# A change to a kernel

A Trainium2 kernel in raw Bass. Each change is traced through the code before it is run; then its result is given, and at the end why.

## The inputs

From the reference program:

~~~python
D_MODEL = 2048
BATCH = 1
SEQ = 512
DEPTH = 2
GRID_W = 64
HEAD_DIM = 128
A_HEADS = 8
A_KV_HEADS = 2
B_HEADS = 4
B_Q_LORA = 512
B_KV_LORA = 256
B_NOPE = 128
B_ROPE = 64
B_V = 128
C_HEADS = 4
WIN_ROWS = 8
WIN_COLS = 16
D_MIX = A_HEADS * HEAD_DIM + B_HEADS * B_V + C_HEADS * HEAD_DIM
Q_BLOCK = 128
ROPE_THETA = 10000.0
NORM_EPS = 1e-6
IN_SPLITS = (
    A_HEADS * HEAD_DIM,
    A_KV_HEADS * HEAD_DIM,
    A_KV_HEADS * HEAD_DIM,
    A_HEADS * HEAD_DIM,
    B_Q_LORA,
    B_KV_LORA,
    B_ROPE,
    B_HEADS * B_V,
    C_HEADS * HEAD_DIM,
    C_HEADS * HEAD_DIM,
    C_HEADS * HEAD_DIM,
    C_HEADS * HEAD_DIM,
)
D_IN = sum(IN_SPLITS)
D_MIX_2 = D_MODEL
EPS = 1e-6
SWA_HEAD_DIM = 64
SWA_HEADS = D_MIX_2 // 2 // SWA_HEAD_DIM
SWA_KV_HEADS = 4
SWA_GROUP = SWA_HEADS // SWA_KV_HEADS
SWA_WIDTH = SWA_HEADS * SWA_HEAD_DIM
SWA_KV_WIDTH = SWA_KV_HEADS * SWA_HEAD_DIM
WINDOW = 128
ROT_DIM = SWA_HEAD_DIM // 4
ROPE_THETA_2 = 500000.0
SG_GROUPS = 8
def setup_inputs(seed=0):
    out = dict(first_inputs(seed))
    for name, value in second_inputs(seed + 1).items():
        if name != "x":
            out[name + "_2"] = value
    return out
def setup_inputs(seed=0):
    import zlib
    import numpy as np
    out = dict(_drawn_inputs(seed))
    spreads = {}
    factors = {'b_mod_2': 4.894,
     'g_post_2': 4.7,
     'swa_sinks_2': 37.338,
     'sg_b_2': 4.845,
     'sg_ln_g_2': 8.0,
     'sg_ln_b_2': 47.18,
     'gla_b_gate_2': 6.691,
     'gla_norm_g_2': 5.774}
    for name, (base, spread) in spreads.items():
        noise = np.random.default_rng([zlib.crc32(name.encode()), seed]).standard_normal(out[name].shape)
        drawn = base * np.exp(spread * noise) if base else spread * noise
        out[name] = __import__('jax').numpy.asarray(drawn.astype(out[name].dtype))
    for name, factor in factors.items():
        out[name] = (out[name] * factor).astype(out[name].dtype)
    return out
~~~

## The kernel

This version passes the check below. Parts that the changes do not touch are left out, as marked.

~~~python
from contextlib import ExitStack
import numpy as np
import concourse.bass as bass
from concourse import mybir
F32 = mybir.dt.float32
F32R = mybir.dt.float32r
I32 = mybir.dt.int32
ALU = mybir.AluOpType
ACT = mybir.ActivationFunctionType
AX = mybir.AxisListType
P = 128
SEQ = 512
TT = SEQ // P
DM = 2048
KC = DM // P
PW = 512
# ... lines 17 to 19 left out
NIN, NIN2 = 12, 11
NINS = NIN, NIN2
NP, NP2 = NIN + NOUT, NIN2 + NOUT
# ... lines 23 to 42 left out
G_H, G_DK, G_DV, G_RANK, CHUNK = 4, 64, 128, 16, 64
PAIRS = S_H // 2 * TT
LEVELS = 6
# ... lines 46 to 48 left out
class Count:
    def __init__(self, sem, per, credit=0):
        self.sem, self.per, self.credit = sem, per, credit
        self.made = 0
    def at(self, blk, l, n):
        return l * self.per[blk] + (self.credit + n + (2 * self.per[0] if blk else 0))
# ... lines 55 to 87 left out
    same = u // CHUNK == t // CHUNK
    sums = np.zeros((P, LEVELS + 2, P), np.float32)
    masks = np.zeros((P, LEVELS + 2, P), np.float32)
    for n in range(LEVELS):
        half = CHUNK >> (n + 1)
        m = t // (2 * half) * (2 * half) + half - 1
        sums[:, n, :] = ((u > m) & (u <= t)) | ((u > t) & (u <= m))
        masks[:, n, :] = (u // (2 * half) == t // (2 * half)) & (u // half % 2 == 0) & (t // half % 2 == 1)
    sums[:, CUM, :] = same & (u <= t)
    sums[:, TAIL, :] = same & (u > t)
    masks[:, LEVELS, :] = u == t
    masks[:, LEVELS + 1, :] = u <= t
    sums /= 16.0
    return band, inv, sums, masks
def build(nc, io, only_first=False):
    with ExitStack() as ctx:
        base = -(-nc.sbuf_base // 64) * 64
        arena_bytes = 212800 // 64 * 64 - 64
        assert base + arena_bytes <= nc.sbuf_usable_end
        place = [base]
        sb_at = {}
        def sb(name, shape, dt=F32, at=None):
            size = int(np.prod(shape[1:])) * 4
            offset = place[0] if at is None else at
            t = nc.alloc_sbuf_tensor_at(name, shape, dt, offset=offset, align_bytes=4)
            if at is None:
                sb_at[name] = offset
                place[0] += size
                assert place[0] <= base + arena_bytes, (name, place[0] - base)
            return t
        ht_at = place[0]
        act_hi = sb("act_hi", [P, KC, SEQ], F32R)
        act_lo = sb("act_lo", [P, KC, SEQ], F32R)
        late = sb("late", [P, 2 * KC * SEQ], at=ht_at)
        Y = sb("Y", [P, TT, DM])
        stage = sb("stage", [P, RS, 2, PW])
        whi = sb("whi", [P, RH, 2, PW], F32R)
# ... lines 125 to 133 stand in the diff
        gmask = sb("gmask", [P, GRID_W])
        rows = sb("rows", [P, P])
        cols = sb("cols", [P, 96])
        csil = sb("csil", [P, KC])
        ctmp = sb("ctmp", [P, KC])
        ones = sb("ones", [P, 2])
        ss = sb("ss", [P, 64])
        rs = sb("rs", [P, 64])
        nv = sb("nv", [P, 3, 64])
        rsq = sb("rsq", [P, TT, A_H])
        nmx = sb("nmx", [P, 4, 2])
# ... lines 145 to 150 stand in the diff
        rtmp = sb("rtmp", [P, 6, TT, ROT // 2], at=wmod_at + 1344)
        pos_i = sb("pos_i", [P, TT], I32, at=wmod_at + 2112)
        pos_f = sb("pos_f", [P, TT], at=wmod_at + 2128)
        freq = sb("freq", [P, ROT // 2], at=wmod_at + 2144)
        bias_c = sb("bias_c", [P, SG_G], at=wmod_at + 2176)
        bnst = sb("bnst", [P, TT, 6], at=wmod_at + 2208)
        mv = sb("mv", [P, TT, 2], at=wmod_at + 2304)
# ... lines 158 to 166 stand in the diff
            names = "abcd"[:len(shape)]
            v = of[:, first:first + size]
            if len(shape) == 1:
                return v
            return v.rearrange(f"p ({' '.join(names)}) -> p {' '.join(names)}",
                               **{n: s for n, s in zip(names, shape)})
        xs = view(0, TT, DM)
        probs = view(PP, 4, SEQ)
        probsT = view(PP + 2048, 4, SEQ)
        tanh_tmp = view(ZT, 2, PW)
        rpb_pad = view(ZV, RPB_P)
        bank = [ctx.enter_context(nc.psum_tensor(f"bank{i}", [P, 512], F32)) for i in range(8)]
        LIN, JOB, OUTB, SCORE, TURN = bank[0:4], bank[0:2], bank[2:4], bank[4:6], bank[6:8]
        PAST = [bank[0:2], bank[6:8]]
        LEVEL = [bank[4:6], bank[0:2]]
        XP = bank[4:8]
        PAIR_SCORE, PAIR_TURN, PAIR_OUT, PAIR_JOB = [bank[2:4], bank[4:6]], bank[6], [bank[7], bank[1]], bank[0]
        MSUM = bank[7]
        SIDE = bank[4:6]
        rpb_dram = nc.dram_tensor("rpb_pad", (2 * C_H * RPB_R, RPB_P), F32, kind="Internal").ap()
        g_dram = nc.dram_tensor("rpb_tiles", (2, P, C_H, GM, GRID_W), F32, kind="Internal").ap()
        mod_dram = nc.dram_tensor("mod_rows", (2, 3 * DM), F32, kind="Internal").ap()
        x_dram = io["out"].rearrange("o (t p) d -> p (o t) d", p=P)
        x_in = io["x"].rearrange("o (t p) d -> p (o t) d", p=P)
        def sem(name):
            return ctx.enter_context(nc.semaphore(name))
        def count(name, per1, per2=None, credit=0):
            return Count(sem(name), (per1, per1 if per2 is None else per2), credit)
        boot_dma = sem("boot_dma")
        boot_rpb = sem("boot_rpb")
        boot_x = [sem(f"boot_x{t}") for t in range(TT)]
        boot_pool = sem("boot_pool")
        boot_pe = sem("boot_pe")
        boot_dve = sem("boot_dve")
        boot_act = sem("boot_act")
        g_built = count("g_built", 16 * 2 * C_H)
        w_landed = [count(f"w_landed{s}", 16 * NP * ND // RS, 16 * NP2 * ND // RS) for s in range(RS)]
        hi_done = count("hi_done", NP * ND, NP2 * ND)
        lo_done = count("lo_done", NP * ND, NP2 * ND, credit=RS)
        w_used = count("w_used", NP * (ND - 1), NP2 * (ND - 1), credit=RH - 1)
        lin_done = count("lin_done", NP * TT, NP2 * TT, credit=1)
        lin_free = [count(f"lin_free{t}", NP, NP2, credit=1) for t in range(TT)]
        xp_done = count("xp_done", 2 * KC)
        xp_hi = count("xp_hi", 2 * KC)
        xp_free = count("xp_free", 2 * KC, credit=4)
        J1, J2 = 46, 29
        job_done = count("job_done", J1, J2)
        job_ev = count("job_ev", J1, J2, credit=2)
        score_done = count("score_done", UNITS, PAIRS)
        max_done = count("max_done", UNITS, 2 * PAIRS)
        exp_done = count("exp_done", UNITS, PAIRS, credit=2)
        turn_done = count("turn_done", UNITS, PAIRS, credit=4)
        pt_done = count("pt_done", UNITS, PAIRS, credit=2)
        pv_done = count("pv_done", UNITS, PAIRS, credit=4)
        fin_done = count("fin_done", UNITS, PAIRS, credit=2)
        sq_done = count("sq_done", TT + TT * NOUT, TT + TT * NOUT)
        tanh_done = count("tanh_done", 16, 16)
        prep = count("prep", 15, 18, credit=TT)
        XS_READY, A_READY, BTM_READY, QPE_READY = 0, 8, 9, 10
        XNEW = 11
        small_in = count("small_in", 16 * 3, 16 * 6)
        a_in = count("a_in", 16 * 3, 0)
        b_in = count("b_in", 16 * 3, 0)
        g_in = count("g_in", 16 * 2, 0)
        S_READY, LA_READY, SG_READY, QC_READY, Y_READY = 8, 9, 10, 11, 13
        XNEW2 = 14
        boot2_dma = sem("boot2_dma")
        angles_done = count("angles_done", 0, 1)
        rot_done = count("rot_done", 0, 2)
        sink_in = count("sink_in", 0, 16)
        sg_in = count("sg_in", 0, 16 * 7)
        gla_in = count("gla_in", 0, 16 * 2)
        gelu_act = count("gelu_act", 0, 4)
        gelu_dve = count("gelu_dve", 0, 4)
        cg_in = count("cg_in", 0, 16)
        cg_hi = count("cg_hi", 0, 1)
        cg_lo = count("cg_lo", 0, 1)
        soft_dve = count("soft_dve", 0, 1)
        soft_act = count("soft_act", 0, 2)
        ajob_done = count("ajob_done", 0, 17)
        ajob_ev = count("ajob_ev", 0, 17, credit=2)
        ge_done = count("ge_done", 0, 2 + 2 * LEVELS)
        gt_done = count("gt_done", 0, 28)
        gte_done = count("gte_done", 0, 28)
        gs_done = count("gs_done", 0, 28)
        gm_done = count("gm_done", 0, 28)
        go_done = count("go_done", 0, TT)
        go_free = count("go_free", 0, 2 * TT)
        go_sq = count("go_sq", 0, TT)
# ... lines 256 to 263 stand in the diff
        dve_link = count("dve_link", DVE_LINKS1, DVE_LINKS2)
        aside = {}
        def apart(eng):
            if eng not in aside:
                aside[eng] = sem(f"aside{len(aside)}")
            eng.sem_inc(aside[eng], 1)
        block = ctx.enter_context(nc.Block())
        qT_c, kT_c, v_c = view(ZT, C_H, SEQ), view(ZK, C_H, SEQ), view(ZV, TT, PW)
        g_c = view(ZQ, C_H, GM, GRID_W)
        q_a, kv_a = view(ZQ, TT, A_H * HD), view(ZV, TT, 2 * A_KV * HD)
        qT_a, kT_a = view(ZT, 4, SEQ), view(ZK, A_KV, SEQ)
        cq_b, ckv_b = view(ZQ, TT, B_Q), view(ZV, TT, B_CKV_W)
        wuq, wukv = view(PP, 4, 768), view(ZK, 2, 1024)
        cos_b = view(PP + 3072, TT, B_ROPE)
        sin_b = view(PP + 3072 + TT * B_ROPE, TT, B_ROPE)
        cqT, ckvT = view(0, 4, SEQ, of=late), view(2048, 2, SEQ, of=late)
        kpT = view(3072, SEQ, of=late)
        qnT, qpT = view(3584, B_H, SEQ, of=late), view(5632, B_H, SEQ, of=late)
        knT, v_b = view(7680, B_H, SEQ, of=late), view(9728, TT, SEQ, of=late)
        qpe = view(11776, TT, B_H * B_ROPE, of=late)
        late_tmp = view(12800, 2, 1024, of=late)
        def ring_free(p, j):
            if j == RH - 1:
                return lin_done, p * TT
            return w_used, p * (ND - 1) + (j - RH + 1 if j >= RH else j - RH + 2)
        def tok(t):
            return slice(t * P, (t + 1) * P)
        def scores_c(h, t):
            return [(qT_c[:, h, tok(t)], kT_c[:, h, :])]
        def scores_a(h, t):
            return [(qT_a[:, h % 4, tok(t)], kT_a[:, h // 4, :])]
        def scores_b(h, t):
            return [(qnT[:, h, tok(t)], knT[:, h, :]), (qpT[0:B_ROPE, h, tok(t)], kpT[0:B_ROPE, :])]
        BR_C = dict(name="C", first=0, heads=C_H, scores=scores_c, v=lambda h, kt: v_c[:, kt, h * HD:(h + 1) * HD],
                    y=Y_C, j0=1)
        BR_A = dict(name="A", first=16, heads=A_H, scores=scores_a,
                    v=lambda h, kt: kv_a[:, kt, (A_KV + h // 4) * HD:(A_KV + h // 4 + 1) * HD], y=0, j0=9)
# ... lines 301 to 330 left out
        assert 1 + len(JOBS_C + JOBS_AK + JOBS_AQ + JOBS_B1 + JOBS_B2 + JOBS_B3) == J1
# ... lines 332 to 336 left out
        qT_p, kT_p = view(ZT, 4, SEQ), view(ZK, 2, SEQ)
# ... lines 338 to 350 left out
        qk_g, vv_g = view(ZV, TT, 2, G_H * G_DK), view(ZK, TT, G_H * G_DV)
# ... lines 352 to 354 left out
        lg, soft = view(ZK, TT * 256), view(ZK + 1024, TT * 256)
# ... lines 356 to 366 left out
        J_CG, J_GATE, J_SGT, J_SG = 11, 12, 14, 16
# ... lines 368 to 370 left out
        def _(sp):
            def double(blk, l, p, j, w, col, width=PW):
                sp.wait_ge(lo_done.sem, lo_done.at(blk, l, p * ND + j + 1 - RS))
                apart(sp)
                src = w[bass.ds(l, 1), 2 * j * P:(2 * j + 2) * P, bass.ds(col, width)]
                sp.dma_start(stage[:, j % RS, :, 0:width], src.rearrange("o (a p) n -> p (o a) n", p=P))\
# ... lines 377 to 383 left out
            def spread(dst, src, landed):
                sp.dma_start(dst, src.broadcast_to([P, src.shape[-1]])).then_inc(landed.sem, 16)
# ... lines 386 to 389 left out
            with sp.Fori(0, 2) as l:
                sp.dma_start(rows[0:KC, :], io["norm_pre"][bass.ds(l, 1), :].rearrange("o (k p) -> (o k) p", p=P))\
                  .then_inc(small_in.sem, 16)
                sp.dma_start(rows[KC:KC + 4, :], io["b_q_norm"][bass.ds(l, 1), :].rearrange("o (k p) -> (o k) p", p=P))\
                  .then_inc(small_in.sem, 16)
                sp.dma_start(rows[KC + 4:KC + 6, :], io["b_kv_norm"][bass.ds(l, 1), :].rearrange("o (k p) -> (o k) p", p=P))\
# ... lines 396 to 403 left out
                sp.dma_start(view(ZQ, C_H * GM * GRID_W),
                             g_dram[bass.ds(l, 1)].rearrange("o p h m k -> (o p) (h m k)")).then_inc(g_in.sem, 16)
# ... lines 406 to 412 left out
                for n, name in enumerate(("a_q_norm", "a_k_norm")):
                    src = io[name][bass.ds(l, 1), :]
                    sp.dma_start(view(PP + 2560 + n * HD, HD), src.broadcast_to([P, HD])).then_inc(a_in.sem, 16)
# ... lines 416 to 420 left out
                sp.dma_start(view(PP, 4, 768), io["b_w_uq"][bass.ds(l, 1)].rearrange("o (k p) n -> p (o k) n", p=P))\
                  .then_inc(b_in.sem, 16)
                sp.dma_start(view(ZK, 2, 1024), io["b_w_ukv"][bass.ds(l, 1)].rearrange("o (k p) n -> p (o k) n", p=P))\
# ... lines 424 to 428 left out
                out_panel(0, l, NIN, io["w_out"], 0, LEAD)
                sp.wait_ge(fin_done.sem, fin_done.at(0, l, UNITS))
                apart(sp)
                spread(view(ZT, DM), io["norm_post"][bass.ds(l, 1), :], gain_in)
                out_panel(0, l, NIN, io["w_out"], LEAD)
# ... lines 434 to 436 left out
                with sp.Fori(NIN + 1, NP) as p:
# ... lines 438 to 440 left out
            sp.wait_ge(mod_used.sem, mod_used.at(0, 2, 0))
# ... lines 442 to 448 left out
            def rows_in(first, src):
                n = src.shape[-1] // P
                sp.dma_start(rows[first:first + n, :], src.rearrange("o (k p) -> (o k) p", p=P)).then_inc(small_in.sem, 16)
            with sp.Fori(0, 2) as l:
                one = bass.ds(l, 1)
# ... lines 454 to 464 left out
                sp.dma_start(cgw[:, :, :], io["w_in_2"][one, :, CG0:CG0 + G_RANK].rearrange("o (k p) n -> p (o k) n", p=P))\
# ... lines 466 to 479 left out
                for half in range(2):
                    sp.dma_start(gate_w[half * G_RANK:(half + 1) * G_RANK, :],
# ... lines 482 to 498 left out
                spread(view(ZK, DM), io["g_post_2"][one, :], gain_in)
# ... lines 500 to 508 left out
        def _(pe):
            def panel(blk, l, p, width=PW, src=None, n0=0, row=None, between=None):
                if src is not None:
                    for k in range(4):
                        turns(blk, l, n0, k, src)
                for j in range(ND):
                    pe.wait_ge(lo_done.sem, lo_done.at(blk, l, p * ND + j + 1))
                    for a in range(2):
                        k = 2 * j + a
                        hi_w, lo_w = whi[:, j % RH, a, 0:width], wlo[:, j % RH, a, 0:width]
                        if src is not None:
                            pe.wait_ge(xp_free.sem, xp_free.at(blk, l, n0 + k + 1))
                            if k + 4 < KC:
                                turns(blk, l, n0, k + 4, src)
                        for t in range(TT):
                            if k == 0:
                                pe.wait_ge(lin_free[t].sem, lin_free[t].at(blk, l, p))
                            out = LIN[t][:, 0:width]
# ... lines 527 to 538 left out
            def turns(blk, l, n0, k, src):
                if src is Y and blk == 1 and k == Y_C // P:
                    pe.wait_ge(prep.sem, prep.at(1, l, Y_READY + 1))
                if src is xs and k % (KC // 2) == 0:
                    pe.wait_ge(prep.sem, prep.at(blk, l, XS_READY + (2 * k // KC + 1) * TT))
                pe.wait_ge(xp_free.sem, xp_free.at(blk, l, n0 + k + 1 - 4))
                for t in range(TT):
                    tr = pe.transpose(XP[k % 4][:, tok(t)], src[:, t, tok(k)], ident[:, :])
                tr.then_inc(xp_done.sem, 1)
            def job(blk, l, n, jb):
# ... lines 549 to 551 left out
                if kind == "turn":
                    for t, src in enumerate(parts):
                        mm = pe.transpose(JOB[n % 2][0:width, t * src.shape[0]:(t + 1) * src.shape[0]], src,
                                          ident[0:src.shape[0], 0:src.shape[0]])
# ... lines 556 to 595 left out
            def mod_row_sum(l, p):
                pe.wait_ge(mod_used.sem, mod_used.at(0, l, (p + 1) * KC))
                pe.wait_ge(mod_ev.sem, mod_ev.at(0, l, p))
                pe.matmul(MSUM[0:1, :], ones[:, 0:1], macc[:, :], start=True, stop=True).then_inc(mod_sum.sem, 1)
# ... lines 600 to 602 left out
            pe.sem_inc(w_used.sem, w_used.credit)
            pe.sem_inc(mod_sum.sem, mod_sum.credit)
            pe.sem_inc(lin_done.sem, lin_done.credit)
            pe.sem_inc(turn_done.sem, turn_done.credit)
            pe.sem_inc(pv_done.sem, pv_done.credit)
# ... lines 608 to 611 left out
            with pe.Fori(0, 2) as l:
# ... lines 613 to 616 left out
                panel(0, l, 0, src=xs)
# ... lines 618 to 644 left out
                banks_free(l, NIN)
# ... lines 646 to 662 left out
                panel(0, l, NIN, src=Y, n0=KC)
                apart(pe)
                panel(0, l, NIN + 1)
                with pe.Fori(NIN + 2, NP) as p:
                    panel(0, l, p, row=p - 5)
                mod_row_sum(l, NIN - 1)
# ... lines 669 to 726 left out
            def decay_sums(l, n, level, pr):
                ajob(l, n, [(gsum[:, level, :], la[:, 2 * pr + i, :], i * 256, 256) for i in range(2)])
            def level_turns(l, g, level, t):
# ... lines 730 to 734 left out
                for w in range(2):
                    for hp in range(2):
                        src = qk_g[:, t, w, tok(hp)] if level == LEVELS else qke[:, s % 2, t % 2, w, tok(hp)]
                        mm = pe.transpose(TURN[g % 2][:, tok(2 * w + hp)], src, ident[:, :])
# ... lines 739 to 751 left out
            def rank_sums(l, j):
# ... lines 753 to 755 left out
                for k in (2 * j, 2 * j + 1):
                    both = lambda: pe.matmul(out[0:2 * G_RANK, :], cgw_hl[:, k, :, :].rearrange("p a r -> p (a r)"),
# ... lines 758 to 760 left out
                    mm = pe.matmul(out[0:G_RANK, :], cgw_hl[:, k, 0, :], act_lo[:, k, :], start=False, stop=False)
                    if k == KC - 1:
                        both().then_inc(job_done.sem, 1)
            def gate_sums(l):
                pe.wait_ge(job_ev.sem, job_ev.at(1, l, J_CG + 1))
                pe.wait_ge(sg_in.sem, sg_in.at(1, l, 112))
                for pr in range(2):
                    apart(pe)
                    for i in range(2):
                        mm = pe.matmul(SIDE[(J_GATE + pr) % 2][:, i * 256:(i + 1) * 256], cgT[0:2 * G_RANK, tok(2 * pr + i)],
                                       gate_w[0:2 * G_RANK, :], start=True, stop=True)
# ... lines 772 to 791 left out
            def gla(l):
# ... lines 793 to 797 left out
                ajob(l, 4, [(la[:, t, tok(hp)], gsum[:, CUM, CHUNK - 1:P:CHUNK], hp * 8 + 2 * t, 2)
# ... lines 799 to 842 left out
            with pe.Fori(0, 2) as l:
# ... lines 844 to 847 left out
                panel(1, l, 0, src=xs)
# ... lines 849 to 861 left out
                panel(1, l, NIN2, src=Y, n0=KC)
# ... lines 863 to 866 left out
        def _(act):
# ... lines 868 to 891 left out
            def take_copy(dst, width=PW, blk=0):
                def go(l, p):
                    for t in (0, 2):
                        act.wait_ge(lin_done.sem, lin_done.at(blk, l, p * TT + t + 1))
                        act.activation(dst(t, p), LIN[t][:, 0:width], ACT.Copy).then_inc(lin_free[t].sem, 1)
                return go
            def take_queries(panel_of):
                def go(l, p):
                    for t in (0, 2):
                        act.wait_ge(lin_done.sem, lin_done.at(1, l, p * TT + t + 1))
                        act.activation(by_pairs(q_s[:, t, panel_of * PW:(panel_of + 1) * PW]),
                                       LIN[t][:, :].rearrange("p (g r d) -> p g r d", g=2, r=4), ACT.Copy)\
                           .then_inc(lin_free[t].sem, 1)
                return go
            def take_tanh(blk=0):
                def go(l, p):
                    for t in range(TT):
# ... lines 909 to 911 left out
                        act.activation(tanh_tmp[:, t % 2, :], LIN[t][:, :], ACT.Tanh, scale=0.5)\
                           .then_inc(tanh_done.sem, 1)
                return go
            def mod_row_out(l, p):
# ... lines 916 to 919 left out
                act.dma_start(mod_dram[bass.ds(l, 1), bass.ds(p * PW, PW)], mrow[:, :]).then_inc(mod_row.sem, 16)
            def in_panel(l, p, take, **kw):
                panel(0, l, p, take, **kw)
            def square_sums(blk, l):
                for t in range(TT):
# ... lines 925 to 928 left out
                    act.activation(xs[:, t, :], Y[:, t, :], ACT.Square, accum_out=ss[:, t:t + 1])\
# ... lines 930 to 953 left out
                act.activation(probs[:, u % 4, 0:w], SCORE[u % 2][:, 0:w], ACT.Exp, accum_out=sm[:, u % 4:u % 4 + 1], **kw)\
                   .then_inc(exp_done.sem, 1)
            def take_turn(blk, l, br, i):
                u = br["first"] + i
                act.wait_ge(turn_done.sem, turn_done.at(blk, l, u + 1))
                act.wait_ge(pv_done.sem, pv_done.at(blk, l, u + 1 - 4))
                w = P * len(range(TT))
                act.activation(probsT[:, u % 4, 0:w], TURN[u % 2][:, 0:w], ACT.Copy).then_inc(pt_done.sem, 1)
            def attention(blk, l, br):
                n = 4 * br["heads"]
                for i in range(n + 2):
                    if i >= 2:
                        take_turn(blk, l, br, i - 2)
                    if i < n:
                        exp(blk, l, br, i)
            def pair_exp(l, i):
                w = P * len(keys_of(i % 4))
                act.wait_ge(turn_done.sem, turn_done.at(1, l, i + 1 - 3))
                for e in range(2):
                    act.wait_ge(max_done.sem, max_done.at(1, l, 2 * i + e + 1))
                    ins = act.activation(probs_p[:, i % 3, e, SINK - w:SINK + 1], PAIR_SCORE[i % 2][e][:, SINK - w:SINK + 1],
                                         ACT.Exp, bias=nmx[:, i % 4, e:e + 1], scale=-1.0,
                                         accum_out=sums_s[:, i % 4, e:e + 1])
                ins.then_inc(exp_done.sem, 1)
            def pair_turned(l, i):
                w = 2 * P * len(keys_of(i % 4))
                act.wait_ge(turn_done.sem, turn_done.at(1, l, i + 1))
                act.wait_ge(pv_done.sem, pv_done.at(1, l, i + 1 - 4))
                act.activation(probsT_p[:, i % 4, 0:w], PAIR_TURN[:, 0:w], ACT.Copy).then_inc(pt_done.sem, 1)
            def swa(l):
                for i in range(PAIRS + 2):
                    if i >= 2:
                        pair_turned(l, i - 2)
                    if i < PAIRS:
                        pair_exp(l, i)
            def out_panel(blk, l, p, after, turned=None, row=None):
                panel(blk, l, p, None, after=after, turned=turned, row=row)
# ... lines 991 to 997 stand in the diff
            act.sem_inc(ajob_ev.sem, ajob_ev.credit)
            act.sem_inc(mod_row.sem, mod_row.credit)
            act.sem_inc(pt_done.sem, pt_done.credit)
            act.wait_ge(boot_pe, 1)
            act.activation(ctmp[:, :], JOB[0][:, 0:KC], ACT.Tanh, scale=0.5).then_inc(boot_act, 1)
            with act.Fori(0, 2) as l:
                square_sums(0, l)
                for j in range(LEAD):
                    split_hi(0, l, 0, j)
                act.wait_ge(job_ev.sem, job_ev.at(0, l, 1))
                in_panel(l, 0, take_copy(lambda t, p: view(0, TT, PW)[:, t, :]), turned=turned_hi(0, l, 0, cols))
                in_panel(l, 1, take_copy(lambda t, p: view(2048, TT, PW)[:, t, :]), row=0)
                in_panel(l, 2, take_copy(lambda t, p: v_c[:, t, :]), row=1)
                in_panel(l, 3, take_tanh(), row=2)
                attention(0, l, BR_C)
                with act.Fori(4, 6) as p:
                    in_panel(l, p, take_copy(lambda t, p: zone[:, bass.ds(ZQ + t * 1024 + (p - 4) * PW, PW)]), row=p - 1)
                in_panel(l, 6, take_copy(lambda t, p: kv_a[:, t, :]), row=5)
                in_panel(l, 7, take_tanh(), row=6)
                in_panel(l, 8, take_tanh())
                attention(0, l, BR_A)
                in_panel(l, 9, take_copy(lambda t, p: cq_b[:, t, :]), next_width=B_CKV_W)
                in_panel(l, 10, take_copy(lambda t, p: ckv_b[:, t, :], B_CKV_W), width=B_CKV_W, row=7)
                in_panel(l, 11, take_tanh(), row=8)
                attention(0, l, BR_B)
                out_panel(0, l, NIN, True, turned=turned_hi(0, l, KC, 0.5))
                out_panel(0, l, NIN + 1, True)
                out_panel(0, l, NIN + 2, True, row=9)
                out_panel(0, l, NP - 1, False, row=10)
                mod_row_out(l, NIN - 1)
            act.wait_ge(mod_row.sem, mod_row.at(0, 2, 0))
            def sines(l):
                def go(j):
                    if j == 5:
                        act.wait_ge(angles_done.sem, angles_done.at(1, l, 1))
                        act.activation(rot[:, 1, :, :], rtmp[:, 2, :, :], ACT.Sin).then_inc(rot_done.sem, 1)
                        act.activation(rot[:, 0, :, :], rtmp[:, 3, :, :], ACT.Sin).then_inc(rot_done.sem, 1)
                return go
            def gelu_between(l):
                def go(j):
# ... lines 1038 to 1044 left out
                    if j % 2 == 0:
                        act.activation(gelu_tmp, x.rearrange("p t n -> p (t n)"), ACT.Square).then_inc(gelu_act.sem, 1)
# ... lines 1047 to 1052 left out
            def rank_high(l):
                def go(j):
                    if j == 3:
                        act.wait_ge(cg_in.sem, cg_in.at(1, l, 16))
                        act.activation(cgw_hl[:, :, 0, :], cgw[:, :, :], ACT.Copy).then_inc(cg_hi.sem, 1)
# ... lines 1058 to 1088 left out
            with act.Fori(0, 2) as l:
# ... lines 1090 to 1094 left out
                panel(1, l, 1, take_queries(1), between=sines(l))
                panel(1, l, 2, take_copy(lambda t, p: kv_s[:, t, :], blk=1), between=rank_high(l))
                with act.Fori(3, 7) as p:
                    panel(1, l, p, take_tanh(1))
                act.wait_ge(sink_in.sem, sink_in.at(1, l, 16))
                swa(l)
                panel(1, l, 7, take_copy(lambda t, p: u_g[:, t, :], blk=1))
                panel(1, l, 8, take_copy(lambda t, p: v_g[:, t, :], blk=1), between=soft_between(l))
                panel(1, l, 9, take_copy(lambda t, p: view(ZV, TT, PW)[:, t, :], blk=1), between=gelu_between(l))
                panel(1, l, 10, take_copy(lambda t, p: vv_g[:, t, :], blk=1))
                gla(l)
                for t in range(TT):
                    act.wait_ge(go_done.sem, go_done.at(1, l, t + 1))
                    for e in range(2):
                        act.activation(og[:, t, :, :].rearrange("p (h e) v -> p e h v", e=2)[:, e, :, :],
                                       bank[2 * t + e][:, 0:256].rearrange("p (h v) -> p h v", h=2), ACT.Copy)                           .then_inc(go_free.sem, 1)
                high = turned_hi(1, l, KC, 0.5)
                def high_then_squares(k):
                    high(k)
                    if k == 2 * LEAD - 1:
                        for t in range(TT):
                            act.wait_ge(go_free.sem, go_free.at(1, l, 2 * t + 2))
                            act.activation(osq[:, t, :, :], og[:, t, :, :], ACT.Square).then_inc(go_sq.sem, 1)
                out_panel(1, l, NIN2, True, turned=high_then_squares)
                with act.Fori(NIN2 + 1, NP2 - 1) as p:
                    out_panel(1, l, p, True)
                out_panel(1, l, NP2 - 1, False)
            for t in range(TT):
                act.wait_ge(prep.sem, prep.at(1, 2, t + 1 - TT))
                act.dma_start(x_dram[:, t, :], Y[:, t, :]).then_inc(x_saved.sem, 16)
        @block.vector
        def _(dve):
            def split_lo(blk, l, p, j, width=PW):
                c = p * ND + j
                dve.wait_ge(hi_done.sem, hi_done.at(blk, l, c + 1))
                used, n = ring_free(p, j)
                dve.wait_ge(used.sem, used.at(blk, l, n))
# ... lines 1132 to 1149 stand in the diff
                    for k in range(2 * LEAD):
                        turned(k)
                for j in range(LEAD, ND):
                    split_lo(blk, l, p, j, width)
                    if turned:
                        turned(2 * j)
                        turned(2 * j + 1)
                    if between:
                        between(j)
                    if mod is not None:
                        mod_pair(l, mod, j - LEAD)
                for j in range(LEAD):
                    if after:
                        split_lo(blk, l, p + 1, j, next_width)
                    if mod is not None:
                        mod_pair(l, mod, ND - LEAD + j)
                if take:
                    take(l, p)
            def take_copy(dst, width=PW, blk=0):
                def go(l, p):
                    for t in (1, 3):
                        dve.wait_ge(lin_done.sem, lin_done.at(blk, l, p * TT + t + 1))
                        dve.tensor_copy(dst(t, p), LIN[t][:, 0:width]).then_inc(lin_free[t].sem, 1)
                return go
            def take_queries(panel_of):
                def go(l, p):
                    for t in (1, 3):
                        dve.wait_ge(lin_done.sem, lin_done.at(1, l, p * TT + t + 1))
                        dve.tensor_copy(by_pairs(q_s[:, t, panel_of * PW:(panel_of + 1) * PW]),
                                        LIN[t][:, :].rearrange("p (g r d) -> p g r d", g=2, r=4)).then_inc(lin_free[t].sem, 1)
                return go
            def take_gate(ycol, n, blk=0):
                def go(l, p):
                    for t in range(TT):
                        dve.wait_ge(tanh_done.sem, tanh_done.at(blk, l, n(p) * TT + t + 1))
                        dve.scalar_tensor_tensor(out=Y[:, t, bass.ds(ycol(p), PW)], in0=tanh_tmp[:, t % 2, :], scalar=1.0,
                                                 in1=LIN[t][:, :], op0=ALU.add, op1=ALU.mult)\
# ... lines 1187 to 1229 left out
            def take_job(blk, l, n, jb):
                kind, parts, width, dst, scale = jb
                dve.wait_ge(job_done.sem, job_done.at(blk, l, n + 1))
                if kind == "turn":
                    src = JOB[n % 2][0:width, 0:sum(s.shape[0] for s in parts)]
                else:
                    src = JOB[n % 2][:, 0:width]
                if isinstance(scale, float) and scale == 1.0:
                    dve.tensor_copy(dst, src).then_inc(job_ev.sem, 1)
                else:
                    dve.tensor_scalar(dst, src, scale, None, ALU.mult).then_inc(job_ev.sem, 1)
# ... lines 1241 to 1274 left out
            def out_panel(blk, l, p, after, between=None, turned=None, mod=None):
                panel(blk, l, p, None, after=after, between=between, turned=turned, mod=mod)
                for t in range(TT):
                    dve.wait_ge(sq_done.sem, sq_done.at(blk, l, TT + (p - NINS[blk]) * TT + t + 1))
                    dve.tensor_tensor(Y[:, t, bass.ds((p - NINS[blk]) * PW, PW)], LIN[t][:, :],
                                      zone[:, bass.ds(ZT + (p - NINS[blk]) * PW, PW)], ALU.mult).then_inc(lin_free[t].sem, 1)
# ... lines 1281 to 1347 left out
            def b_between(l):
                junk = view(ZT + 1024, PW)
                def go(j):
                    if j == 2:
                        for t in range(TT):
                            dve.wait_ge(lin_free[t].sem, lin_free[t].at(0, l, 11))
                        for t in range(TT):
                            for x, o in ((cq_b[:, t, :], 0), (ckv_b[:, t, 0:B_KV], TT)):
                                dve.tensor_tensor_reduce(junk[:, 0:x.shape[-1]], x, x, float(B_Q // x.shape[-1]), 0.0,
# ... lines 1357 to 1371 left out
            dve.sem_inc(lo_done.sem, lo_done.credit)
            for c in lin_free:
                dve.sem_inc(c.sem, c.credit)
            for c in (xp_free, job_ev, fin_done, prep):
                dve.sem_inc(c.sem, c.credit)
            dve.wait_ge(boot_act, 1)
            dve.scalar_tensor_tensor(out=csil[:, :], in0=ctmp[:, :], scalar=1.0, in1=JOB[0][:, 0:KC],
                                     op0=ALU.add, op1=ALU.mult).then_inc(boot_dve, 1)
            dve.wait_ge(boot_dve, 1)
            dve.tensor_scalar(csil[:, :], csil[:, :], 0.5, None, ALU.mult).then_inc(boot_dve, 1)
            with dve.Fori(0, 2) as l:
# ... lines 1383 to 1404 left out
                with dve.Fori(4, 6) as p:
                    panel(0, l, p, take_copy(lambda t, p: zone[:, bass.ds(ZQ + t * 1024 + (p - 4) * PW, PW)]), mod=p)
# ... lines 1407 to 1441 left out
                out_panel(0, l, NIN, True, gain_landed, turned=turned_lo(0, l, KC, 0.5))
                with dve.Fori(NIN + 1, NP - 1) as p:
                    out_panel(0, l, p, True, mod=p - 4)
                out_panel(0, l, NP - 1, False, mod=NIN - 1)
                residual(0, l)
                assert dve_link.made == DVE_LINKS1, dve_link.made
# ... lines 1448 to 1541 left out
            def gelu_between(l):
                def go(j):
# ... lines 1544 to 1548 left out
                    if j == 2:
                        dve.wait_ge(soft_act.sem, soft_act.at(1, l, 2))
                        dve.scalar_tensor_tensor(out=la[:, :, :].rearrange("p t n -> p (t n)"), in0=lg, scalar=0.0, in1=soft,
# ... lines 1552 to 1612 left out
            def spatial(l, n):
                dve.wait_ge(job_done.sem, job_done.at(1, l, J_SG + n + 1))
                for i in range(2):
                    g = 2 * n + i
                    tmp = view(PP + (n % 2) * PW + i * 256, TT, SG_C)
                    src = SIDE[(J_SG + n) % 2][:, i * 256:(i + 1) * 256].rearrange("p (t c) -> p t c", t=TT)
                    ins = dve.scalar_tensor_tensor(out=tmp, in0=src, scalar=bias_c[:, g:g + 1],
# ... lines 1620 to 1630 left out
            def rank_low(l):
                def go(j):
                    if j == 5:
                        dve.wait_ge(cg_hi.sem, cg_hi.at(1, l, 1))
                        dve.tensor_tensor(cgw_hl[:, :, 1, :], cgw[:, :, :], cgw_hl[:, :, 0, :].bitcast(F32), ALU.subtract)\
                           .then_inc(cg_lo.sem, 1)
                return go
            def gates_between(l):
                def go(j):
                    if j == 2:
                        dve.wait_ge(job_done.sem, job_done.at(1, l, J_CG + 1))
                        dve.tensor_copy(cgT[0:2 * G_RANK, :], SIDE[J_CG % 2][0:2 * G_RANK, :]).then_inc(job_ev.sem, 1)
# ... lines 1643 to 1732 left out
            with dve.Fori(0, 2) as l:
# ... lines 1734 to 1755 left out
                dve.wait_ge(dve_link.sem, dve_link.now(1, l))
                swa(l)
                panel(1, l, 7, take_copy(lambda t, p: u_g[:, t, :], blk=1))
                panel(1, l, 8, take_copy(lambda t, p: v_g[:, t, :], blk=1), between=gates_between(l))
                panel(1, l, 9, take_copy(lambda t, p: view(ZV, TT, PW)[:, t, :], blk=1), between=gelu_between(l))
                panel(1, l, 10, take_copy(lambda t, p: vv_g[:, t, :], blk=1), between=norm_between(l))
                for t in range(TT):
                    dve.wait_ge(lin_free[t].sem, lin_free[t].at(1, l, NIN2))
                gla(l)
                def gains(j):
                    if j == 2:
                        gla_roots(l)
                    elif j in (3, 4):
                        gla_gated(l, (2 * j - 6, 2 * j - 5))
                    if j == ND - 1:
                        g = view(ZT, DM)
                        dve.wait_ge(gain_in.sem, gain_in.at(1, l, 48))
                        dve.tensor_tensor(g, g, view(ZV, DM), ALU.add).then_inc(dve_link.next(), 1)
                        dve.wait_ge(dve_link.sem, dve_link.now(1, l))
                        dve.tensor_tensor(g, g, view(ZK, DM), ALU.mult).then_inc(dve_link.next(), 1)
                        dve.wait_ge(dve_link.sem, dve_link.now(1, l))
                out_panel(1, l, NIN2, True, gains, turned=turned_lo(1, l, KC, 0.5))
                with dve.Fori(NIN2 + 1, NP2 - 1) as p:
                    out_panel(1, l, p, True)
                out_panel(1, l, NP2 - 1, False)
                residual(1, l)
                assert dve_link.made == DVE_LINKS2, dve_link.made
        @block.gpsimd
        def _(pool):
            pool.sem_inc(mod_used.sem, mod_used.credit)
            pool.memset(ident[:, :], 0.0).then_inc(boot_pool, 1)
            pool.memset(ones[:, :], 1.0).then_inc(boot_pool, 1)
            pool.memset(view(ZV, RPB_P + 1), 0.0).then_inc(boot_pool, 4)
            pool.wait_ge(boot_pool, 6)
            pool.affine_select(out=ident[:, :], in_=ident[:, :], compare_op=ALU.not_equal, fill=1.0,
                               base=0, pattern=[[-1, P]], channel_multiplier=1).then_inc(boot_pool, 1)
# ... lines 1792 to 1803 stand in the diff
                        src = bass.AP(tensor=rpb_dram.tensor,
                                      offset=((l * C_H + h) * RPB_R + 1 - rr) * RPB_P + GRID_W - 1,
                                      ap=[[RPB_P, GM], [-1, GRID_W], [1, GRID_W]])
                        pool.dma_start(g_dram[l, rr * GRID_W:(rr + 1) * GRID_W, h].rearrange("c m k -> m c k"), src)\
                            .then_inc(g_built.sem, 16)
            for l in range(2):
                if l == 0:
                    pool.wait_ge(boot_rpb, 16)
                    pool.dma_start(rpb_dram, rpb_pad[0:2 * C_H * RPB_R, :]).then_inc(boot_rpb, 16)
                    pool.wait_ge(boot_rpb, 32)
                bias_tiles(l)
                with pool.Fori(0, NIN) as p:
                    mod_loads(l, p)
INPUTS = ["x", "norm_pre", "norm_post", "w_in", "a_q_norm", "a_k_norm", "b_q_norm", "b_kv_norm", "b_w_uq", "b_w_ukv",
          "c_rpb", "w_out", "c_2", "positions_2", "w_mod_2", "b_mod_2", "g_pre_2", "g_post_2", "w_in_2", "w_out_2",
          "swa_sinks_2", "sg_w_2", "sg_b_2", "sg_ln_g_2", "sg_ln_b_2", "gla_w_gate_up_2", "gla_b_gate_2",
          "gla_norm_g_2"]
def kernel(**inputs):
    import concourse.bacc as bacc
    from concourse.bass_utils import run_bass_kernel_spmd
    nc = bacc.Bacc("TRN2", target_bir_lowering=False, num_devices=1)
    rope_a, rope_b, near = tables()
    arrays = {name: np.ascontiguousarray(inputs[name]) for name in INPUTS}
    band, freq, sums, masks = tables_2()
    arrays |= {"rope_a": rope_a, "rope_b": rope_b, "near_mask": near, "band": band, "freq": freq,
               "gla_sums": sums, "gla_masks": masks}
    io = {name: nc.dram_tensor(f"in_{name}", a.shape, mybir.dt.from_np(a.dtype), kind="ExternalInput").ap()
          for name, a in arrays.items()}
    io["out"] = nc.dram_tensor("out_0", (1, SEQ, DM), F32, kind="ExternalOutput").ap()
    build(nc, io)
    r = run_bass_kernel_spmd(nc, [{f"in_{name}": a for name, a in arrays.items()}], core_ids=[0])
    return r.results[0]["out_0"]
~~~

## The check

Each version is built for the chip and then run in the instruction-level simulator with its race detector on. The run must end, and the outputs must be finite and agree with the reference within bounds. A version can fail by a data race, a semaphore race, a deadlock, NaN or inf, wrong values, a read of memory that it has not written, or a refusal by the build. The simulator fills memory that was never written with NaN and refuses most reads of bytes that still belong to an earlier tile.

## Change 1, to the kernel above

~~~diff
--- before.py
+++ after.py
@@ -125,9 +125,7 @@
         wlo = sb("wlo", [P, RH, 2, PW], F32R)
         zone_at = place[0]
         zone = sb("zone", [P, 14336])
-        wmod = sb("wmod", [P, 2, PW])
-        mprod = sb("mprod", [P, PW])
-        junk = sb("junk", [P, PW])
+        wmod = sb("wmod", [P, 2, 2, PW])
         macc = sb("macc", [P, PW])
         mrow = sb("mrow", [1, PW])
         ident = sb("ident", [P, P])
@@ -145,6 +143,8 @@
         sm = sb("sm", [P, 4])
         ri = sb("ri", [P, 4, 2])
         wmod_at = sb_at["wmod"]
+        mprod = sb("mprod", [P, PW], at=wmod_at + 8 * PW)
+        junk = sb("junk", [P, PW], at=wmod_at + 12 * PW)
         band = sb("band", [P, 2 * P], at=wmod_at)
         sinks = sb("sinks", [P, S_H], at=wmod_at + 1024)
         rot = sb("rot", [P, 2, TT, ROT // 2], at=wmod_at + 1088)
@@ -158,9 +158,9 @@
         decay = sb("decay", [P, 2, 8], at=wmod_at + 2336)
         sums_s = sb("sums_s", [P, 4, 2], at=wmod_at + 2400)
         cgw = sb("cgw", [P, KC, G_RANK], at=wmod_at + 2432)
-        cgw_hl = sb("cgw_hl", [P, KC, 2, G_RANK], F32R, at=sb_at["mprod"])
-        la = sb("la", [P, TT, 256], at=sb_at["junk"])
-        assert sb_at["macc"] == sb_at["junk"] + 4 * PW
+        cgw_hl = sb("cgw_hl", [P, KC, 2, G_RANK], F32R, at=wmod_at + 8 * PW)
+        la = sb("la", [P, TT, 256], at=wmod_at + 12 * PW)
+        assert sb_at["macc"] == wmod_at + 16 * PW
         PP, ZQ, ZT, ZK, ZV = 0, 4096, 8192, 10240, 12288
         def view(first, *shape, of=zone):
             size = int(np.prod(shape))
@@ -256,8 +256,8 @@
         end_in = count("end_in", 16, 16)
         gain_in = count("gain_in", 16, 16 * 3)
         x_saved = count("x_saved", 16 * TT)
-        mod_landed = [count(f"mod_landed{s}", 16 * NIN * KC // 2, 0) for s in range(2)]
-        mod_used = count("mod_used", NIN * KC, 0, credit=2)
+        mod_landed = [count(f"mod_landed{s}", 16 * NIN * KC // 4, 0) for s in range(2)]
+        mod_used = count("mod_used", NIN * KC, 0, credit=4)
         mod_sum = count("mod_sum", NIN, 0, credit=1)
         mod_ev = count("mod_ev", NIN, 0, credit=1)
         mod_row = count("mod_row", 16 * NIN, 0, credit=1)
@@ -991,7 +991,8 @@
                 for t in range(TT):
                     act.wait_ge(sq_done.sem, sq_done.at(blk, l, TT + (p - NINS[blk]) * TT + t - 1))
                     act.wait_ge(lin_done.sem, lin_done.at(blk, l, p * TT + t + 1))
-                    act.activation((mprod, junk)[t % 2][:, :], LIN[t][:, :], ACT.Square,
+                    squares = (mprod, junk)[t % 2][:, :] if blk else view(ZK + t % 2 * PW, PW)
+                    act.activation(squares, LIN[t][:, :], ACT.Square,
                                    accum_out=ss[:, bass.ds(TT + t * NOUT + p - NINS[blk], 1)]).then_inc(sq_done.sem, 1)
             act.sem_inc(exp_done.sem, exp_done.credit)
             act.sem_inc(mod_ev.sem, mod_ev.credit)
@@ -1132,18 +1133,18 @@
                 dve.tensor_tensor(wlo[:, j % RH, :, 0:width], stage[:, j % RS, :, 0:width],
                                   whi[:, j % RH, :, 0:width].bitcast(F32), ALU.subtract).then_inc(lo_done.sem, 1)
             def mod_pair(l, q, i):
+                dve.wait_ge(mod_landed[i % 2].sem, mod_landed[i % 2].at(0, l, 16 * (q * (KC // 4) + i // 2 + 1)))
                 for k in (2 * i, 2 * i + 1):
                     m = q * KC + k
-                    dve.wait_ge(mod_landed[k % 2].sem, mod_landed[k % 2].at(0, l, 16 * (q * (KC // 2) + i + 1)))
                     if k == 0:
                         dve.wait_ge(mod_sum.sem, mod_sum.at(0, l, q))
                         apart(dve)
-                        dve.tensor_scalar(macc[:, :], wmod[:, 0, :], csil[:, 0:1], None, ALU.mult)\
+                        dve.tensor_scalar(macc[:, :], wmod[:, 0, 0, :], csil[:, 0:1], None, ALU.mult)\
                            .then_inc(mod_used.sem, 1)
                     else:
-                        dve.wait_ge(mod_used.sem, mod_used.at(0, l, m))
+                        dve.wait_ge(mod_used.sem, mod_used.at(0, l, m + 2))
                         apart(dve)
-                        dve.scalar_tensor_tensor(out=macc[:, :], in0=wmod[:, k % 2, :], scalar=csil[:, k:k + 1],
+                        dve.scalar_tensor_tensor(out=macc[:, :], in0=wmod[:, i % 2, k % 2, :], scalar=csil[:, k:k + 1],
                                                  in1=macc[:, :], op0=ALU.mult, op1=ALU.add).then_inc(mod_used.sem, 1)
             def panel(blk, l, p, take, width=PW, after=True, next_width=PW, between=None, turned=None, mod=None):
                 if turned:
@@ -1792,12 +1793,12 @@
             pool.dma_start(rpb_pad[0:2 * C_H * RPB_R, 48:48 + RPB_C],
                            io["c_rpb"].rearrange("l h r c -> (l h r) c")).then_inc(boot_rpb, 16)
             def mod_loads(l, p):
-                for k in range(KC):
-                    pool.wait_ge(mod_used.sem, mod_used.at(0, l, p * KC + k + 1 - 2))
+                for i in range(KC // 2):
+                    pool.wait_ge(mod_used.sem, mod_used.at(0, l, p * KC + 2 * i + 2 - 4))
                     apart(pool)
-                    src = io["w_mod_2"][bass.ds(l, 1), k * P:(k + 1) * P, bass.ds(p * PW, PW)]
-                    pool.dma_start(wmod[:, k % 2, :], src.rearrange("o p n -> (o p) n"))\
-                        .then_inc(mod_landed[k % 2].sem, 16)
+                    src = io["w_mod_2"][bass.ds(l, 1), 2 * i * P:(2 * i + 2) * P, bass.ds(p * PW, PW)]
+                    pool.dma_start(wmod[:, i % 2, :, :], src.rearrange("o (a p) n -> p (o a) n", p=P))\
+                        .then_inc(mod_landed[i % 2].sem, 16)
             def bias_tiles(l):
                 for h in range(C_H):
                     for rr in range(2):
~~~

### Trace

1. The diff in order.
   - Arena: `wmod` becomes `[P, 2, 2, PW]`; `mprod` and `junk` stop taking arena space.
   - `mprod` and `junk` are placed at `wmod_at + 8 * PW` and `+ 12 * PW`.
   - `cgw_hl`, `la` and the `macc` assert are restated from `wmod_at`.
   - `mod_landed` per-layer count is `16 * NIN * KC // 4`; `mod_used` credit goes from 2 to 4.
   - ScalarE out-panel squares go to `view(ZK + t % 2 * PW, PW)` in block 0, and stay in `mprod`/`junk` in block 1.
   - VectorE `mod_pair`: one landed wait per pair, a `mod_used` wait at `m + 2`, reads of `wmod[:, i % 2, k % 2, :]`.
   - Pool `mod_loads`: 8 DMAs per panel, two k rows each, slot `i % 2`.

2. Arena bytes. The old run was `wmod` 4096, `mprod` 2048, `junk` 2048, so `macc` began at `wmod_at + 8192`. The new `wmod` is 2·2·512·4 = 8192, so `macc` begins at the same offset, and `16 * PW` = 8192 satisfies the assert. `mprod` is at 4096 and `junk` at 6144, as before. The total does not grow. Now both alias slot 1 of `wmod` (bytes 4096 to 8191).

3. Do ScalarE squares overwrite a live `wmod` slot 1 in block 0? VectorE still runs `mod_pair` in the out panels (`mod=p - 4`, `mod=NIN - 1`). The new expression selects `view(ZK + ...)` when `blk` is 0, so the alias is not written there. Block 1 has no mod loads: SP passes `sp.wait_ge(mod_used.sem, mod_used.at(0, 2, 0))` first, and the value asked is 2·192 + 4 = 388, equal to credit 4 plus 384 increments.

4. Is ZK (words 10240 to 11263) free in the block 0 out panels? Printed users in block 0 are `kT_c`, `kT_a` and `wukv`. The gain is spread into `view(ZT, DM)`, words 8192 to 10239, which stops just before ZK. The square of panel NIN waits `lin_done` of that panel, which the PE raises after its earlier jobs and scores; the Trainium skill's TensorE page says matmuls complete in program order. The same page gives that order only to matmuls, which suffices for these PE reads.

5. Slot reuse of the squares: before square t, ScalarE waits `sq_done` at `TT + (p - NINS[blk]) * TT + t - 1`, meaning squares through t − 2 have completed. Buffers alternate by `t % 2`, so that write pair is ordered. VectorE waits on all four `sq_done` counts before finishing the panel, so its later writes into ZK in the next layer follow. `residual` and lines 1187 to 1229 are left out; nothing printed makes them use ZK, `mprod` or `junk` in block 0.

6. The new DMA operands. Destination `wmod[:, i % 2, :, :]` is `[128, 2, 512]`; source rows `2 * i * P` to `(2 * i + 2) * P` rearranged `"o (a p) n -> p (o a) n"` give `[128, 2, 512]`. Partition is dim 0 on the SBUF side, and the later dims stay within the partition. For i = 0 row half a = 0 holds k = 0 and a = 1 holds k = 1, matching the read `wmod[:, i % 2, k % 2, :]`. For i = 7, k = 14 and 15, slot 1. `wmod[:, 0, 0, :]` for k = 0 matches too.

7. `mod_landed` counts. Each slot gets 4 DMAs per panel, so 12·4·16 = 768 per layer, and `16 * 12 * 16 // 4` = 768. VectorE waits `16 * (q * 4 + i // 2 + 1)`: q = 0, i = 0 asks 16 on slot 0; i = 1 asks 16 on slot 1; i = 2 asks 32 on slot 0; q = 11, i = 7 asks 16·48 = 768 on slot 1. Could a later DMA of the same slot feed an earlier wait? The Pool wait must hold pair i until pair i − 2 has been used.

8. That Pool wait is `mod_used.at(0, l, p * KC + 2 * i + 2 - 4)`. `at` returns `l * per + credit + n` for block 0. With credit 4: i = 0 asks 4 − 2 = 2; i = 1 asks 4; both pass on the credit that Pool adds at the start. i = 2 asks 4 + 2 = 6, credit plus the two ops of pair 0. i = 7 asks 4 + 12 = 16, credit plus twelve ops, pairs 0 to 5. Each slot has one DMA in flight, which closes the question of step 7. In this convention the credit is added inside `at`, and `n` counts completed VectorE ops.

9. Now the accumulate chain on VectorE under the same convention: `dve.wait_ge(mod_used.sem, mod_used.at(0, l, m + 2))`. The sources of `mod_used` are Pool's `sem_inc(mod_used.sem, mod_used.credit)` and one increment per VectorE op in `mod_pair`. Before op m exactly m ops have been issued in the layer, so the most the semaphore can show is `l * 192 + 4 + m`.
   - l = 0, q = 0, k = 0: waits `mod_landed[0]` at 16 and `mod_sum` at its credit; issues, and the semaphore goes from 4 to 5.
   - k = 1, m = 1: asks `at(0, 0, 3)` = 4 + 3 = 7. The value is 5.

10. Could anything else raise it from 5 to 7? The old form was credit 2 and `at(0, l, m)` = 2 + m, exactly the prior op's completion, so the passing code had no surplus increments. The other limits agree: PE's `mod_row_sum` waits `(p + 1) * KC`, which is credit plus sixteen ops per panel; SP's 388 equals the exact total. The next increment would come from the op behind this very wait, in order on VectorE. The raised credit is counted once by `at` and two more are asked for by `m + 2`. The wait is never met.

11. Consequence: VectorE stops in its first mod pair. Pool stops at i = 2, which asks 6 against 5. VectorE then issues no further `split_lo`, so `lo_done` stops rising; PE's `panel` waits on `lo_done`, and SP's stage loads wait on it too. ScalarE then waits on `w_landed`. Every engine is left waiting.

12. Weighing: layout, shapes, landed counts, Pool pacing and the ZK squares close on the printed lines. The VectorE wait for 7 with 5 available at m = 1 is independent of schedule and occurs in layer 0, long before any output. The forecast is a hang at the first mod pair.

Verdict before the run: it deadlocks (chance of passing: 3 in 100).

### Result

The version deadlocked.

~~~text
DeadlockException: Deadlock detected!
simulate(): machine quiescent with 5 timeline(s) still parked — deadlock:
  Core 0: DVE waits for an instruction of its own.
  The program has branches, so an instruction said to be still to come may never run.
  Core 0: DVE is stuck at I-13092 (EventSemaphore, just before kernel.py:1147): mod_used (Sem168) is 5 and must be >= 7. DVE I-13086 (TensorScalarPtr, kernel.py:1142) adds 1 on each pass of its loop, and DVE is stuck in that loop at I-13092; 159 more instructions would add to it.
  Core 0: PL is stuck at I-19333 (EventSemaphore, just before kernel.py:1800): mod_used (Sem168) is 5 and must be >= 6. DVE I-13086 (TensorScalarPtr, kernel.py:1142) adds 1 on each pass of its loop, and DVE is stuck in that loop at I-13092; 159 more instructions would add to it.
  Core 0: PE is stuck at I-1904 (RegisterAlu, just before kernel.py:546): lo_done (Sem114) is 5 and must be >= 6. DVE I-13031 (TensorTensor, kernel.py:1133) adds 1 on each pass of its loop, and DVE is stuck in that loop at I-13092; 207 more instructions would add to it.
  Core 0: SP is stuck at I-195 (EventSemaphore, just before kernel.py:376): lo_done (Sem114) is 5 and must be >= 6. DVE I-13031 (TensorTensor, kernel.py:1133) adds 1 on each pass of its loop, and DVE is stuck in that loop at I-13092; 207 more instructions would add to it.
  ... the rest is left out
~~~

## Trying a fix

Steps 9 and 10 found it: at m = 1 the VectorE wait asks `mod_used` for 7 where credit 4 plus one op gives 5, as the DVE line reports; the Pool line's 5 against 6 and the `lo_done` waits follow. `at` adds the credit, so the wait must name `m`.

~~~diff
--- before.py
+++ after.py
@@ -1143,5 +1143,5 @@
                            .then_inc(mod_used.sem, 1)
                     else:
-                        dve.wait_ge(mod_used.sem, mod_used.at(0, l, m + 2))
+                        dve.wait_ge(mod_used.sem, mod_used.at(0, l, m))
                         apart(dve)
                         dve.scalar_tensor_tensor(out=macc[:, :], in0=wmod[:, i % 2, k % 2, :], scalar=csil[:, k:k + 1],
~~~

The wait becomes credit plus m, met exactly by the previous op, so each accumulation into `macc` follows the last one. Pool then gets 6 at i = 2, and the totals 768 and 388 agree. The paired DMAs from i = 2 on, the alias of `mprod` and `junk` with slot 1, and the squares in ZK now run for the first time. Left-out block 0 users of `mprod`, `junk` or ZK, such as lines 1187 to 1229, are the remaining risk. Chance of passing: 77 in 100.

The patched version passed the check.

The pass confirms that the wait at `m` is met and that paired loads, aliased slot 1 and the ZK squares run together in the simulator; the patched version was not run on a chip. The patch cures the fault: each accumulate still waits for the previous write of `macc`. It gives up no part of the change and adds no order. No other printed wait on `mod_used` needs mending. The forecast's risk over lines 1187 to 1229 was a guess at left-out lines.

## Why change 1 failed

The rule comes from `Count.at`, which already adds the credit, so for block 0 `n` is the number of completed VectorE operations. Before the change the wait named `m`, which the previous operation satisfied whatever the credit was. A chip would hang too: the debugging page of the Trainium skill names an unsatisfiable semaphore wait as a cause of kernel hangs. No chip run is shown (not run).

The trace in hindsight. The forecast of a hang was right. Step 9 decided it, and step 10 closed the possibility of surplus increments; both hold, as does step 11's Pool wait. Recounting the slot bytes, 768, 388 and the waits at i = 7 gives the trace's values.

Step 4's freedom of ZK rests partly on left-out lines of the block 0 schedule, and step 5 says as much for `residual`. Step 11's ScalarE wait on `w_landed` is not in the printed part of the message. The pass of the patched version settles, in the simulator, the doubts about the ZK squares, the aliased slot, the DMA shapes and the Pool pacing, since it changes only the one wait.

To carry over. When a change raises a semaphore's credit, recompute every wait on it with the helper that adds the credit. For a wait on an engine's own increments, compare the value asked with the initial credit plus the increments of the operations already issued and any that other engines can still make.
